# A change to a kernel

A Trainium2 kernel in Tile. Each change is traced through the code before it is run; then its result is given, and at the end why.

## The inputs

From the reference program:

~~~python
D_MODEL = 1024
BATCH = 1
SEQ = 512
DEPTH = 2
GRID_W = 64
CTX_LEN = 256
D_MIX = D_MODEL
HEAD_DIM = 64
D_ATT = D_MIX // 4
D_RWKV = D_MIX // 4
D_POOL = D_MIX // 4
D_FOUR = D_MIX - D_ATT - D_RWKV - D_POOL
N_Q_HEADS = D_ATT // HEAD_DIM
N_KV_HEADS = 2
D_KV = N_KV_HEADS * HEAD_DIM
N_RWKV_HEADS = D_RWKV // HEAD_DIM
POOL_WINDOWS = (2, 4, 8, 16)
N_POOL_GROUPS = 4
POOL_GROUP = D_POOL // N_POOL_GROUPS
N_FOUR_GROUPS = 4
FOUR_GROUP = D_FOUR // N_FOUR_GROUPS
DECAY_RANK = 32
ICL_RANK = 32
GATE_RANK = 64
D_FF = 2816
Q_BLOCK = 128
ROPE_THETA = 10000.0
LN_EPS = 1e-5
QK_EPS = 1e-6
GN_EPS = 64e-5
N_SUB = 3
DEEPNORM_ALPHA = (2 * DEPTH) ** 0.25
DEEPNORM_BETA = (8 * DEPTH) ** -0.25
SPLIT_SIZES = (D_ATT, D_KV, D_KV, D_RWKV, D_RWKV, D_RWKV, D_RWKV, D_POOL, D_FOUR)
D_IN = D_ATT + 2 * D_KV + 4 * D_RWKV + D_POOL + D_FOUR
kernel_name = "hybrid_headgroup_dit_block"
F32 = jnp.float32
~~~

The reference program's inputs, by name, type and shape:

~~~text
x: float32 [1, 512, 1024]
c: float32 [1, 1024]
ctx: float32 [1, 256, 1024]
c_ctx: float32 [1024]
w_mod: float32 [2, 1024, 9216]
b_mod: float32 [2, 9216]
ln_g: float32 [2, 3, 1024]
ln_b: float32 [2, 3, 1024]
w_ffn_in: float32 [2, 2, 1024, 5632]
w_ffn_out: float32 [2, 2, 2816, 1024]
w_in: float32 [2, 1024, 2048]
q_norm_g: float32 [2, 64]
k_norm_g: float32 [2, 64]
rwkv_mu: float32 [2, 6, 256]
decay_w0: float32 [2, 2, 256]
decay_w1: float32 [2, 2, 256, 32]
decay_w2: float32 [2, 2, 32, 256]
icl_a0: float32 [2, 2, 256]
icl_a1: float32 [2, 2, 256, 32]
icl_a2: float32 [2, 2, 32, 256]
gate_g1: float32 [2, 256, 64]
gate_g2: float32 [2, 64, 256]
k_k: float32 [2, 256]
k_a: float32 [2, 256]
r_k: float32 [2, 4, 64]
gn_g: float32 [2, 256]
gn_b: float32 [2, 256]
pool_w: float32 [2, 4, 64, 64]
pool_scale: float32 [2, 256]
fourier_w: float32 [2, 256, 256]
w_out: float32 [2, 1024, 1024]
~~~

## The kernel

This version passes the check below. Parts that the changes do not touch are left out, as marked.

~~~python
import math
from contextlib import ExitStack
import numpy as np
import concourse.bass as bass
import concourse.tile as tile
from concourse import mybir
from concourse.masks import make_identity
F32 = mybir.dt.float32
F32R = mybir.dt.float32r
BF16 = mybir.dt.bfloat16
AF = mybir.ActivationFunctionType
ALU = mybir.AluOpType
AX = mybir.AxisListType
PSUM = bass.MemoryType.PSUM
DRAM = bass.MemoryType.DRAM
D = 1024
SEQ = 512
CTX = 256
DEPTH = 2
# ... lines 20 to 22 left out
ALPHA = (2 * DEPTH) ** 0.25
# ... lines 24 to 27 left out
NTOK = {"L": SEQ, "C": CTX}
TILES = {"L": (0, 1, 2, 3), "C": (4, 5)}
TOK0 = {"L": CTX, "C": 0}
GRID_W = 64
MID = (5, 7)
BUFS = {"q": 33, "f": 4, "w": 8, "raw": 4}
class K:
    def __init__(self, ctx, tc, A):
        self.tc, self.nc, self.A = tc, tc.nc, A
        self.ctx = ctx
        self.const = ctx.enter_context(tc.tile_pool(name="const", bufs=1))
        self.sb = ctx.enter_context(tc.tile_pool(name="sb", bufs=1))
        self.small = ctx.enter_context(tc.tile_pool(name="small", bufs=1))
        self.dram = ctx.enter_context(tc.tile_pool(name="dram", bufs=1, space=DRAM))
# ... lines 42 to 44 left out
        self.gate = {}
        self.res = {}
        nc = self.nc
        self.ident = self.const.tile([128, 128], F32, name="ident")
# ... lines 49 to 54 left out
        self.half = self.const.tile([128, 1], F32, name="half")
        nc.vector.memset(self.half[:], 0.5)
    def nm(self, base):
        self.uid += 1
        return f"{base}_{self.uid}"
    def slot(self, shape, dt=F32, name="q", tag="q"):
        return self.sb.tile(shape, dt, tag=tag, name=self.nm(name), bufs=BUFS[tag])
    def sm(self, shape, name, bufs=2, dt=F32):
        return self.small.tile(shape, dt, tag=name, name=self.nm(name), bufs=bufs)
    def ps(self, shape, name="ps", tag="ps"):
        return self.psum.tile(shape, F32, tag=tag, name=self.nm(name), bufs=self.psum_bufs[tag])
# ... lines 66 to 71 left out
    def unit(self, src):
        nc = self.nc
        raw = self.slot([128, 1024], name="raw", tag="raw")
        nc.sync.dma_start(raw[:], src)
        hi = self.slot([128, 1024], F32R, "whi", "w")
        lo = self.slot([128, 1024], F32R, "wlo", "w")
        nc.scalar.copy(hi[:], raw[:])
        nc.vector.tensor_tensor(lo[:], raw[:], hi[:].bitcast(F32), op=ALU.subtract)
        return hi, lo
    def split(self, hi, lo, src):
        self.nc.scalar.copy(hi, src)
        self.nc.vector.tensor_tensor(lo, src, hi.bitcast(F32), op=ALU.subtract)
    def mm3(self, out, st, mv, start, stop):
        nc = self.nc
        nc.tensor.matmul(out, st[0], mv[0], start=start, stop=False)
        nc.tensor.matmul(out, st[0], mv[1], start=False, stop=False)
        nc.tensor.matmul(out, st[1], mv[0], start=False, stop=stop)
# ... lines 89 to 96 left out
    def first_load(self):
# ... lines 98 to 121 left out
        for s in range(2):
            t = self.scrow["LC"[s]] = self.slot([128, 1024], name="scrow")
            for half in range(2):
                p = self.ps([128, 512], "srp")
                for k in range(4):
                    kk = half * 4 + k
# ... lines 128 to 136 left out
        self.load_x("C")
    def first_cols(self, k, s):
# ... lines 139 to 147 left out
        elif s == "L":
# ... lines 149 to 152 left out
            row = self.slot([2, 256], name="rfirst", tag="f")
            nc.scalar.copy(row[:], p[0:2, 0:256])
            for x in range(2):
                nc.tensor.transpose(p[:, 256 + 2 * x:258 + 2 * x], row[:, x * 128:(x + 1) * 128], self.ident[0:2, 0:2])
            nc.vector.tensor_tensor(c[:, :, :, k], p[:, 256:260].rearrange("p (x s) -> p x s", x=2),
                                    b[:, :, k, None].to_broadcast([128, 2, 2]), op=ALU.add)
    def mod_alloc(self, l, sub, streams="LC"):
        nc = self.nc
        b = self.sm([128, 24], "bmod", bufs=3)
        nc.sync.dma_start(b[:], self.A["b_mod"][l, :, sub * 24:(sub + 1) * 24])
        for s in streams:
            self.mod[l, sub, s] = self.sm([128, 24], f"mod{s}", bufs=3)
        self.mod[l, sub, "b"] = b
    def mod_chunk(self, l, sub, i, streams="LC"):
# ... lines 167 to 174 left out
    def mod_tasks(self, l, sub, plan):
        return [(lambda i=i: self.mod_chunk(l, sub, i, [s for s in plan if i < plan[s]]))
                for i in range(max(plan.values()))]
    def mod_finish(self, l, sub, s, n=24, a=0):
        m = self.mod[l, sub, s]
        self.nc.vector.tensor_tensor(m[:, a:n], m[:, a:n], self.mod[l, sub, "b"][:, a:n], op=ALU.add)
# ... lines 181 to 195 stand in the diff
        m = self.mod[l, sub, s]
        gp = self.sm([128, 8], f"gp{s}", bufs=2)
        bp = self.sm([128, 8], f"bp{s}", bufs=2)
        nc.vector.tensor_scalar(gp[:], m[:, 8:16], 1.0, None, op0=ALU.add)
        if ln is None:
            nc.vector.tensor_copy(bp[:], m[:, 0:8])
        else:
            gc = self.sm([128, 2, 8], "lncol", bufs=2)
            nc.sync.dma_start(gc[:], self.A["ln_cols"][ln[0], ln[1]])
            nc.vector.tensor_tensor(bp[:], gp[:], gc[:, 1], op=ALU.mult)
            nc.vector.tensor_tensor(bp[:], bp[:], m[:, 0:8], op=ALU.add)
            nc.vector.tensor_tensor(gp[:], gp[:], gc[:, 0], op=ALU.mult)
        return gp, bp
    def load_x(self, s):
        for i, t in enumerate(TILES[s]):
            self.res[t] = self.slot([128, 1024], name="res")
            self.nc.sync.dma_start(self.res[t][:], self.A["x" if s == "L" else "ctx"][i * 128:(i + 1) * 128, :])
    def to_h(self, s, gp, bp, before=None):
        nc = self.nc
        n = NTOK[s]
        per = 1024 // n
        h = {}
        for k in range(8):
            if k % per == 0:
                hi = self.slot([128, per, n], F32R, f"hhi{s}")
                lo = self.slot([128, per, n], F32R, f"hlo{s}")
# ... lines 222 to 224 left out
            for i, t in enumerate(TILES[s]):
                nc.tensor.transpose(p[:, i * 128:(i + 1) * 128], self.res[t][:, k * 128:(k + 1) * 128], self.ident[:])
            nc.scalar.activation(hi[:, k % per], p[:], AF.Identity, scale=gp[:, k:k + 1], bias=bp[:, k:k + 1])
# ... lines 228 to 232 left out
            eng = nc.gpsimd if k % 2 else nc.vector
            eng.tensor_tensor(lo[:, k % per], h32[:], hi[:, k % per].bitcast(F32), op=ALU.subtract)
            h[k] = (hi[:, k % per], lo[:, k % per])
        return h
    def layer_norm(self, t):
        nc = self.nc
        r = self.res[t]
        st = self.sm([128, 2, 6], "bnst", bufs=3)
        mv = self.sm([128, 2], "bnmv", bufs=3)
        rs = self.sm([128, 1], "rstd", bufs=3)
        for i in range(2):
            nc.vector.bn_stats(st[:, i], r[:, i * 512:(i + 1) * 512])
# ... lines 245 to 249 left out
    def rows(self, ln, factor):
        nc = self.nc
        out = []
        for i in range(2):
            t = self.slot([128, 1024], name="abrow")
            nc.sync.dma_start(t[:], self.A["ln_rows"][ln[0], ln[1], i:i + 1].to_broadcast([128, 1024]))
            if factor != 1.0:
                nc.scalar.mul(t[:], t[:], factor)
            out.append(t)
        return out
    def scale_res(self, t, ab):
        nc = self.nc
        r = self.res[t]
        nc.gpsimd.tensor_tensor(r[:], r[:], ab[0][:], op=ALU.mult)
        nc.gpsimd.tensor_tensor(r[:], r[:], ab[1][:], op=ALU.add)
# ... lines 265 to 268 left out
    def unspill(self, t):
        d = self.res[t]
        r = self.slot([128, 1024], name="res")
        self.nc.sync.dma_start(r[:], d[:])
        self.res[t] = r
    def evac(self, p, t, s, dh):
        nc = self.nc
        y = self.slot([128, 512], name="y", tag="f")
        sl = slice(dh * 512, (dh + 1) * 512)
        nc.vector.tensor_tensor(y[:], p[:], self.gate[s][:, sl], op=ALU.mult)
        nc.vector.tensor_tensor(self.res[t][:, sl], self.res[t][:, sl], y[:], op=ALU.add)
# ... lines 280 to 282 left out
    def g1(self, ws, fs, s, h, act, mixed=False, mid=None):
        if mixed:
            parts = [self.g1_out(f, s, act) for f in fs]
            todo = [(a, i, k) for k in range(8) for a in range(len(fs)) for i in range(2)]
        else:
            parts = []
            todo = [(a, i, k) for a in range(len(fs)) for i in range(2) for k in range(8)]
# ... lines 290 to 298 left out
    def g1_out(self, f, s, act):
        n = NTOK[s]
        if s == "L":
            pg, pu = self.ps([128, n], "pg")[:], self.ps([128, n], "pu")[:]
            a = self.slot([128, 2, n], F32R, "actL")
            act[s, f] = (a[:, 0], a[:, 1])
        else:
            p = self.ps([128, 2, n], "pgu")
            pg, pu = p[:, 0], p[:, 1]
# ... lines 308 to 318 left out
    def g2_half(self, l, j, fs, dh, act, streams):
# ... lines 320 to 322 left out
                p[t] = self.ps([128, 512], "py")
        for f in fs:
            if f % 2 == 0:
                u = [x[:].rearrange("p (f d) -> p f d", f=2) for x in self.unit(self.A["w_ffn_out"][l, j, f // 2, dh])]
            for s in streams:
                for i, t in enumerate(TILES[s]):
                    hi, lo = act[s, f]
# ... lines 330 to 335 left out
    def g2_last(self, l, j, fs, act, streams, done):
# ... lines 337 to 341 left out
        for s in streams:
            for i, t in enumerate(TILES[s]):
                c = slice(i * 128, (i + 1) * 128)
                for dh in range(2):
                    p = self.ps([128, 512], "py")
                    for f in fs:
                        hi, lo = act[s, f]
# ... lines 349 to 353 left out
    def ffn(self, l, j, streams, to_h, done, bg=(), pre=None, w01=None):
# ... lines 355 to 380 left out
    def mixer_params(self, l):
        nc, A = self.nc, self.A
        P = {}
# ... lines 384 to 419 left out
        col = P["cols"]
# ... lines 421 to 429 left out
        for fc in range(2):
            src = P["lora1"][:, fc, 0:128].rearrange("p (d t r) -> p d t r", d=2, t=2)
# ... lines 432 to 437 left out
        for fc in range(2):
# ... lines 439 to 441 left out
        for fc in range(2):
# ... lines 443 to 457 left out
    def w_in_qkv(self, l, h, to_h, streams, last):
        nc = self.nc
        us = [[x[:].rearrange("p (k c) -> p k c", k=2) for x in self.unit(self.A["w_qkv"][l, kp])] for kp in range(4)]
        z = {}
        h["L"] = to_h("L")
        for s in streams:
            c0 = 256 if (last and s == "C") else 0
            for i, t in enumerate(TILES[s]):
# ... lines 466 to 470 left out
                for k in range(8):
                    u = us[k // 2]
                    hi, lo = h[s][k]
# ... lines 474 to 482 left out
    def rwkv_in(self, l, h, P, streams, emit):
        nc = self.nc
        e = P["e"]
        R = {}
# ... lines 487 to 492 left out
            def f(s, p):
                n = NTOK[s]
                z, su = R[s, "zu"], R[s, "su"]
                nc.scalar.copy(z[:, fc], p[:])
                nc.vector.tensor_tensor(su[:, fc, 1:n - 1], z[:, fc, 0:n - 2], z[:, fc, 2:n], op=ALU.add)
                nc.vector.tensor_copy(su[:, fc, 0:n:n - 1], z[:, fc, 1:n - 1:n - 3])
            return f
        def sink_mix(name, mi, fc):
            def f(s, p):
                n = NTOK[s]
                o = R[s, name]
                b = self.slot([128, n], name="mixb", tag="f")
                nc.scalar.mul(o[:, fc], p[:], e[:, fc, mi:mi + 1])
                nc.scalar.mul(b[:], p[:], e[:, fc, 6 + mi:7 + mi])
                nc.vector.tensor_tensor(o[:, fc, 1:], o[:, fc, 1:], b[:, :n - 1], op=ALU.add)
                nc.vector.tensor_tensor(o[:, fc, :n - 1], o[:, fc, :n - 1], b[:, 1:], op=ALU.add)
            return f
        for fc in range(2):
            self.w_in_fm(l, 10 + fc, h, streams, sink_u(fc))
        self.lora1(P, R, streams)
        for fc in range(2):
            self.w_in_fm(l, 6 + fc, h, streams, sink_mix("k", 1, fc))
        for fc in range(2):
            self.w_in_fm(l, 8 + fc, h, streams, sink_mix("v", 2, fc))
        self.knorm(P, R, streams)
        for fc in range(2):
            self.w_in_fm(l, 4 + fc, h, [s for s in streams if s in emit], sink_mix("r", 0, fc))
        return R
    def lora1(self, P, R, streams):
# ... lines 522 to 524 left out
        G = Ah[0:64]
# ... lines 526 to 550 left out
    def knorm(self, P, R, streams):
        nc = self.nc
        col = P["cols"]
        nk = self.sm([128, 2, 1], "nkk")
        nc.vector.tensor_scalar(nk[:], col[:, :, 6:7], math.sqrt(0.5), None, op0=ALU.mult)
        for s in streams:
            n = NTOK[s]
            nt = n // 128
# ... lines 559 to 566 left out
            rs = self.sm([128, nt, 4], f"krs{s}")
# ... lines 568 to 575 left out
            for fc in range(2):
                pb = self.ps([128, n], "pkb", "rk")
                nc.tensor.matmul(pb[:], self.chselT[:, fc * 128:(fc + 1) * 128], rT, start=True, stop=True)
                nc.vector.scalar_tensor_tensor(R[s, "kk"][:, fc], k[:, fc], nk[:, fc], pb[:], op0=ALU.mult, op1=ALU.mult)
    def group_decay(self, P, R, s, d, o, emit, first):
# ... lines 581 to 586 left out
        E, En = gb[:, 0], gb[:, 1]
# ... lines 588 to 595 left out
        for fc in range(2):
# ... lines 597 to 604 left out
        for fc in range(2):
# ... lines 606 to 608 left out
        for fc in range(2):
            nc.scalar.activation(ta[:, fc], p[:, fc], AF.Tanh, scale=0.5, bias=e[:, fc, 14 + d:15 + d])
        for fc in range(2):
            nc.scalar.activation(kf[:, fc], ta[:, fc], AF.Identity, scale=e[:, fc, 12:13], bias=e[:, fc, 13:14])
        kd = kf
        kds = R[s, "kds"][:, :, o:o + 256] if emit else None
        if emit and (s, o) not in first:
# ... lines 616 to 619 left out
        return dict(E=E, En=En, ta=ta, kd=kd, pc=pc, kds=late)
    def group_start(self, P, R, s, off, emit, first):
        nc = self.nc
        G = {"s": s, "off": off, "emit": emit}
# ... lines 624 to 629 left out
    def group_pair(self, R, G, cp):
        nc = self.nc
        s, off, emit = G["s"], G["off"], G["emit"]
        nx = 2 if emit else 1
        AR = self.slot([128, 2, 2, 2, 2, 64], name="AR")
        BK = self.slot([128, 2, 2, 2, 2, 64], name="BK", tag="w")
        A = self.slot([128, 32, 32], name="NTX", tag="w")
        NT = A[64:96]
        ch = slice(128 * cp, 128 * cp + 128)
        cq = "p f (c q) -> p f c q"
        mul = lambda o, a, b: nc.vector.tensor_tensor(o, a, b, op=ALU.mult)
        H = {"G": G, "cp": cp, "gram": [], "A": A, "AR": AR}
        for d in range(2):
            D = G["D"][d]
# ... lines 644 to 647 left out
            E, En = [D[n][:, :, ch].rearrange(cq, c=2) for n in ("E", "En")]
            o = off[d]
            kk = nat(R[s, "kk"], o)
# ... lines 651 to 663 left out
            for fc in range(2):
                for c in range(2):
                    for hh in range(2):
                        q = slice(64 * hh, 64 * hh + 64)
# ... lines 668 to 670 left out
            for hh in range(2):
                nc.vector.tensor_tensor(gr[:, 4 * hh:4 * hh + 4, 0:64 * nx], p[hh][:].rearrange("p f c q -> p (f c) q")[:, :, 0:64 * nx],
                                        self.cmask[:, d, None, 0:64 * nx].to_broadcast([128, 4, 64 * nx]), op=ALU.mult)
            for b in range(2):
                q = slice(32 * b, 32 * b + 32)
                nc.scalar.mul(NT[:, :, 16 * b + 8 * d:16 * b + 8 * d + 8].rearrange("p t u -> p u t"), gr[q, :, 32 * b:32 * b + 32], -1.0)
            H["gram"].append(gr)
        T = self.slot([128, 2, 2, 256], name="bkT")
        UV = self.slot([128, 2, 2, 256], name="uv")
        for d in range(2):
            p = self.ps([128, 2, 256], "pbk", "rk")
            for c in range(2):
                for fc in range(2):
                    nc.tensor.transpose(p[:, c, fc * 128:(fc + 1) * 128], BK[:, d, fc, c].rearrange("p x q -> p (x q)"), self.ident[:])
            nc.scalar.copy(T[:, d], p[:])
        p = self.ps([128, 2, 256], "pv", "rk")
        for d in range(2):
            v = R[s, "v"][:, :, off[0] + 128 * cp:off[0] + 128 * cp + 128] if d == 0 else G["vr"][:, :, ch]
            for fc in range(2):
                nc.tensor.transpose(p[:, d, fc * 128:(fc + 1) * 128], v[:, fc], self.ident[:])
        for c in range(2):
            nc.scalar.copy(UV[64:128, :, c], p[64 * c:64 * c + 64])
        H["T"], H["UV"] = T, UV
        if cp:
            for D in G["D"]:
                if D["kds"] is not None:
                    nc.gpsimd.tensor_tensor(D["kds"], D["kds"], D["kd"], op=ALU.add)
        return H
    def group_solve(self, H):
        nc = self.nc
        A = H["A"]
        X1T, XT, NT = A[0:32], A[32:64], A[64:96]
        fl = "p a b -> p (a b)"
        def w(shape, name):
            return self.slot(shape, name=name, tag="w")
        M = w([128, 32, 32], "M")
        nc.vector.transpose(M[0:32].rearrange(fl), NT.rearrange(fl))
        nc.scalar.copy(M[32:64], M[0:32])
        nc.gpsimd.tensor_copy(M[64:96], M[0:32])
        nc.vector.transpose(M[96:128].rearrange(fl), NT.rearrange(fl))
        XS = w([128, 1024], "Xs")
        X, tmp, Pm = XS[:, 0:256].rearrange("p (t i) -> p t i", i=32), XS[:, 256:512], XS[0:32, 512:1024].rearrange("p (u t) -> p u t", t=32)
# ... lines 713 to 724 stand in the diff
        Xb = M[0:32].rearrange("p (x t) u -> p x t u", x=4)
        for x in range(4):
            nc.vector.transpose(Xb[:, x].rearrange(fl), X[32 * x:32 * x + 32].rearrange(fl))
        nc.vector.transpose(X1T.rearrange(fl), XT.rearrange(fl))
        p = self.ps([32, 16, 32], "pm1", "sv")
        for u in range(16):
            nc.tensor.matmul(p[:, u], H["gram"][u // 8][0:32, u % 8, 32:64], X1T[:, :, u], start=True, stop=True)
        nc.scalar.mul(Pm, p[:], -1.0)
        for d in range(2):
            gr = H["gram"][d]
            nc.gpsimd.memset(gr[32:64, :, 0:32], 0.0)
            for b in range(2):
                us = slice(16 * b + 8 * d, 16 * b + 8 * d + 8)
                for x in range(4):
                    eng = nc.gpsimd.tensor_copy if x % 2 else nc.scalar.copy
                    eng(gr[32 * b:32 * b + 32, :, 32 * b + x:32 * b + 32:4], Xb[:, x, :, us].rearrange("p t u -> p u t"))
        p = self.ps([32, 16, 32], "pm2", "sv")
        for u in range(16):
            nc.tensor.matmul(p[:, u].rearrange("p (t x) -> p x t", x=4), Pm[:, u], Xb[:, :, :, 16 + u], start=True, stop=True)
        for d in range(2):
            nc.scalar.copy(H["gram"][d][0:32, :, 32:64], p[:, 8 * d:8 * d + 8])
    def chain(self, R, H, final):
        nc = self.nc
        G, cp = H["G"], H["cp"]
        s, off, emit = G["s"], G["off"], G["emit"]
        nx = 2 if emit else 1
        m = 64 * nx
        for cc in range(2):
            c = 2 * cp + cc
            for d in range(2):
                for fc in range(2):
                    S = self.S[d, fc]
                    AR, T, UV = H["AR"][:, d, fc, cc], H["T"][:, d, cc], H["UV"][:, d, cc]
                    gr = H["gram"][d]
                    PC = G["PC"][d][:, fc, c:c + 1]
                    fsl = slice(fc * 128, fc * 128 + 128)
                    hd = [(slice(fc * 128 + 64 * x, fc * 128 + 64 * x + 64), slice(64 * x, 64 * x + 64), 4 * x + 2 * fc + cc)
                          for x in range(2)]
                    bank = self.ps([128, 3, 128], "pch", "ch")
# ... lines 764 to 767 left out
                    Wz = self.sm([64, 128], "Wz", bufs=4)
                    nc.scalar.copy(Wz[:], z[0:64])
                    if emit:
# ... lines 771 to 775 left out
                    if emit:
                        for fh, h, u in hd:
                            nc.tensor.matmul(z[64:128, h], gr[0:64, u, 64:128], UV[0:64, fh], start=False, stop=(h.start == 64))
                    if not (final and c == 3):
                        SP = self.sm([128, 128], "SP", bufs=4)
                        nc.scalar.mul(SP[:], S, PC)
                        nc.tensor.matmul(pS, T[:, fsl], UV[:, fsl], start=True, stop=True)
                        for fh, h, u in hd:
                            nc.vector.scalar_tensor_tensor(S[h, h], pS[h, h], PC[h], SP[h, h], op0=ALU.mult, op1=ALU.add)
                    if emit:
                        a = off[d] // 64 + (c if d == 0 else 3 - c)
                        Y = R[s, "Y"][64 * (a % 2):64 * (a % 2) + 64, a // 2, fsl]
                        if (s, a, fc) in self.ywritten:
                            nc.vector.tensor_tensor(Y, Y, z[64:128], op=ALU.add)
# ... lines 790 to 807 stand in the diff
        nc.vector.tensor_tensor(dl, st[:, :, 1], st[:, :, 4], op=ALU.subtract)
        nc.vector.tensor_tensor(dl, dl, dl, op=ALU.mult)
        nc.vector.tensor_tensor(var, st[:, :, 2], st[:, :, 5], op=ALU.add)
        nc.vector.tensor_scalar(var, var, 1.0 / 64, GN_EPS, op0=ALU.mult, op1=ALU.add)
# ... lines 812 to 834 stand in the diff
        t1 = self.slot([128, 1024], name="kTqC")
        t2 = self.slot([128, 1024], name="vqC")
        kT, V = t1[:, 0:768], t2[:, 0:768].rearrange("p (t e) -> p t e", t=6)
        F["k"] = kT
        qt = self.slot([128, 2, SEQ], name="qT")
        qT = {"L": [qt[:, 0], qt[:, 1]], "C": [t1[:, 768:1024], t2[:, 768:1024]]}
        for s in streams:
            qon = not (last and s == "C")
            if qon:
                F["q", s] = qT[s]
            for i, t in enumerate(TILES[s]):
# ... lines 846 to 850 left out
                ss = self.sm([128, 6], "qss")
                nc.vector.tensor_reduce(ss[:, 0:nh], sq[:, 0, 0:nh], axis=AX.X, op=ALU.add)
                nc.vector.tensor_scalar(ss[:, 0:nh], ss[:, 0:nh], 1.0 / 64, QK_EPS, op0=ALU.mult, op1=ALU.add)
                nc.gpsimd.tensor_tensor(ss[:, 0:nh], ss[:, 0:nh], self.neghalf[:, 0:nh], op=ALU.pow)
                nc.vector.tensor_tensor(zh, zh, ss[:, 0:nh, None].to_broadcast([128, nh, 64]), op=ALU.mult)
                if qon:
                    zq = zz[:, 0:256].rearrange("p (h e) -> p h e", e=64)
                    nc.vector.tensor_tensor(zq, zq, P["qkg"][:, None, 0:64].to_broadcast([128, 4, 64]), op=ALU.mult)
                zk = zz[:, 256:384].rearrange("p (h e) -> p h e", e=64)
                nc.vector.tensor_tensor(zk, zk, P["qkg"][:, None, 64:128].to_broadcast([128, 2, 64]), op=ALU.mult)
                src = zh
                if s == "L":
                    c2 = self.crope[:, 0, i, None, :].to_broadcast([128, 6, 64])
                    s2 = self.crope[:, 1, i, None, :].to_broadcast([128, 6, 64])
# ... lines 865 to 869 left out
                    src = ro
                p = self.ps([128, 3, 128], "pqT", "ch")
                nc_ = 3 if qon else 1
                for c in range(nc_):
                    nc.tensor.transpose(p[:, c], src[:, 2 * c:2 * c + 2].rearrange("p h e -> p (h e)"), self.ident[:])
                if qon:
                    for x in range(2):
                        nc.scalar.copy(F["q", s][x][:, i * 128:(i + 1) * 128], p[:, x])
                nc.scalar.copy(kT[:, TOK0[s] + i * 128:TOK0[s] + (i + 1) * 128], p[:, nc_ - 1])
                nc.scalar.copy(V[:, t], zz[:, 384:512])
                F["v"][t] = V[:, t]
        return F
    def attend(self, F, s, mix):
        units = [(i, h2, kv) for i in range(NTOK[s] // 128) for h2 in range(2) for kv in range(2)]
        prev = None
        for u in units + [None]:
            E = self.att_soft(F, s, u) if u else None
            if prev:
                self.att_out(F, s, mix, *prev)
            prev = (u, E)
            yield
    def att_soft(self, F, s, unit):
        nc = self.nc
        i, h2, kv = unit
        nk = 768 if s == "L" else 256
        r = slice(64 * kv, 64 * kv + 64)
        E = self.slot([128, nk], name="pexp", tag="f")
        mx = self.sm([128, 6], "mx", bufs=4)
        pieces = [(0, 256), (256, 768)] if nk == 768 else [(0, 256)]
        for x, (a, b) in enumerate(pieces):
            p = self.ps([128, b - a], "psc")
            nc.tensor.matmul(p[:], F["q", s][h2][r, i * 128:(i + 1) * 128], F["k"][r, a:b], start=True, stop=True)
            nc.vector.tensor_tensor_reduce(out=E[:, a:b], in0=p[:], in1=self.zero[:].to_broadcast([128, b - a]), op0=ALU.add, op1=ALU.max, scale=1.0,
                                           scalar=-3.0e38, accum_out=mx[:, x:x + 1])
# ... lines 904 to 910 stand in the diff
        i, h2, kv = unit
        nk = 768 if s == "L" else 256
        keys = [4, 5, 0, 1, 2, 3][:nk // 128]
        pieces = [(0, 256), (256, 768)] if nk == 768 else [(0, 256)]
        ET = self.slot([128, nk], name="pT", tag="f")
        for (a, b) in pieces:
            p = self.ps([128, b - a], "ppT")
            for c in range(a, b, 128):
                nc.tensor.transpose(p[:, c - a:c - a + 128], E[:, c:c + 128], self.ident[:])
            nc.scalar.copy(ET[:, a:b], p[:])
        po = self.ps([128, 128], "po")
        for x, t in enumerate(keys):
            nc.tensor.matmul(po[64 * h2:64 * h2 + 64], F["v"][t][:, 64 * kv:64 * kv + 64], ET[:, x * 128:(x + 1) * 128],
                             start=(x == 0), stop=(x == len(keys) - 1))
        nc.scalar.copy(mix[s][64 * h2:64 * h2 + 64, kv, i * 128:(i + 1) * 128], po[64 * h2:64 * h2 + 64])
    def pool_in(self, l, h, streams):
        nc = self.nc
        Z = {}
        for fc in range(2):
            t = self.slot([128, 1024], name="zpool")
            Z["L", fc] = t[:, 0:528]
            Z["C", fc] = t[:, 528:800]
            for s in streams:
                n = NTOK[s]
                nc.vector.memset(Z[s, fc][:, 0:8], 0.0)
                nc.vector.memset(Z[s, fc][:, n + 8:n + 16], 0.0)
            self.w_in_fm(l, 12 + fc, h, streams, lambda s, p: nc.scalar.copy(Z[s, fc][:, 8:8 + NTOK[s]], p[:]))
        return Z
    def pool_mix(self, P, Z, s, mix):
        nc = self.nc
        n = NTOK[s]
        col = P["cols"]
        for fc in range(2):
            z = Z[s, fc]
            a = self.slot([128, n + 16], name="pa", tag="f")
            b = self.slot([128, n + 16], name="pb", tag="f")
            add = lambda o, x, y: nc.vector.tensor_tensor(o, x, y, op=ALU.add)
            N = n + 16
            add(a[:, 1:N], z[:, 0:N - 1], z[:, 1:N])
            add(b[:, 2:N - 1], a[:, 1:N - 2], a[:, 3:N])
            if fc == 0:
                w = (a, b)
            else:
                add(a[:, 4:N - 3], b[:, 2:N - 5], b[:, 6:N - 1])
                add(b[:, 8:N - 7], a[:, 4:N - 11], a[:, 12:N - 3])
                w = (a, b)
            out = self.slot([128, n], name="pooled", tag="f")
            for x in range(2):
                r = slice(64 * x, 64 * x + 64)
                q = w[x]
                ed = q[r, 8:8 + n].rearrange("p (a b) -> p a b", b=8)[:, ::n // 8 - 1]
                nc.vector.tensor_tensor(ed, ed, self.cpool[r, fc, 0:16].rearrange("p (a b) -> p a b", b=8), op=ALU.mult)
                nc.vector.scalar_tensor_tensor(out[r], q[r, 8:8 + n], self.cpool[r, fc, 16:17], z[r, 8:8 + n],
# ... lines 964 to 970 stand in the diff
        if "C" in streams:
            Z["C"] = self.slot([128, 2, CTX], name="zfC")[:]
        for fc in range(2):
            self.w_in_fm(l, 14 + fc, h, streams, lambda s, p: nc.scalar.copy(Z[s][:, fc], p[:]))
        return Z
    def four_tables(self):
        t = {s: self.slot([128, 1024], name="ftab", tag="f") for s in "LC"}
        self.nc.sync.dma_start(t["L"][:], self.A["k_fL"])
        self.nc.sync.dma_start(t["C"][:, 0:256], self.A["k_fC"])
        return t
    def four_mix(self, P, Z, tabs, s, mix):
        nc = self.nc
        n = NTOK[s]
        m = n // 2
        nt = m // 128
        cs, Zs = P["cs"], Z[s]
        tab = tabs[s][:, 0:nt * 2 * m].rearrange("p (t c) -> p t c", t=nt)
        eo = self.slot([128, 2, 2, m], name="feo", tag="f")
        for x, op in enumerate((ALU.add, ALU.subtract)):
            nc.vector.tensor_tensor(eo[:, x, :, 1:m], Zs[:, :, 1:m], Zs[:, :, n - 1:m:-1], op=op)
        nc.vector.tensor_copy(eo[:, 0, :, 0:1], Zs[:, :, 0:1])
        nc.vector.memset(eo[:, 1, :, 0:1], 0.0)
        y = self.slot([128, 1024], name="fz", tag="f")
        W = tabs["C"][:, 256:256 + 2 * (m + 1)] if s == "L" else y[:, 512:512 + 2 * (m + 1)]
        W = W.rearrange("p (f t) -> p f t", f=2)
        sc = 1.0 / math.sqrt(64.0 * n)
        for x in range(2):
            w = (m + 2 - x) // 2
            nc.vector.tensor_scalar(W[:, :, x::2], Zs[:, :, m:m + 1].to_broadcast([128, 2, w]), sc * (1 - 2 * x), None, op0=ALU.mult)
        for t in range(nt):
            p = self.ps([128, 2, 256], "pfz", "rk")
            for x in range(2):
                for fc in range(2):
                    nc.tensor.matmul(p[:, x], eo[:, x, fc, t * 128:(t + 1) * 128], cs[:, fc, x], start=(fc == 0), stop=(fc == 1))
            nc.scalar.copy(y[:, t * 512:(t + 1) * 512], p[:].rearrange("p x f -> p (x f)"))
        for fc in range(2):
            p = self.ps([128, n], "pf", "ch")
            for g in range(2):
                nc.tensor.matmul(p[:, 0:m + 1], cs[:, g, 0, fc * 128:(fc + 1) * 128], W[:, g], start=(g == 0), stop=False)
            for x in range(2):
                c = (slice(0, m + 1), slice(m + 1, n))[x]
# ... lines 1012 to 1043 stand in the diff
        streams = ["L", "C"]
        emit = ["L"] if last else ["L", "C"]
        self.emit = emit
        both = "C" in emit
        z = self.w_in_qkv(l, h, to_h, streams, last)
        for s in emit:
            for t in TILES[s]:
                self.spill(t)
        P = self.mixer_params(l)
# ... lines 1053 to 1068 stand in the diff
            R["C", "kds"], R["C", "Y"] = t[:, 0], t[:, 1]
# ... lines 1070 to 1086 stand in the diff
                for n in ("kds", "Y"):
                    R["L", n] = self.slot([128, 2, SEQ], name=n + "L")[:]
                R["L", "Y"] = R["L", "Y"].rearrange("p a (b c) -> p (a b) c", c=256)
            g = self.group_start(P, R, s, off, em, first)
            for cp in range(2):
                H = self.group_pair(R, g, cp)
                self.group_solve(H)
                fill(4)
                if prev:
                    with hot():
                        self.chain(R, prev, False)
# ... lines 1098 to 1119 stand in the diff
        return d
    def fetch(self, d):
        t = self.slot(list(d.shape), name="mixback")
        self.nc.sync.dma_start(t[:], d[:])
        return t[:]
def backbone(ctx, tc, A, out):
# ... lines 1126 to 1130 left out
    cols = {}
    def finish(l, sub, plan, ln):
        for s, n in plan.items():
            k.mod_finish(l, sub, s, n)
            cols[s] = k.affine_cols(l, sub, s, ln)
    def to_h(s):
        return k.to_h(s, *cols[s])
    late = []
    def first_h(s):
        si = "LC".index(s)
        h = k.to_h(s, k.cfirst[:, 1, si], k.cfirst[:, 0, si], k.first_cols)
        late.extend(TILES[s])
        if s == "C":
            for t in late:
                nc.scalar.mul(k.res[t][:], k.res[t][:], ALPHA)
        return h
    def next_h(scale):
        def f(s):
            h = to_h(s)
            scale(s)
            return h
        return f
    for l in range(DEPTH):
        last = l == DEPTH - 1
        st = ["L", "C"]
        st2 = ["L"] if last else st
        bg = []
        if l > 0:
            k.mod_rows()
            for s in st:
                k.make_gate(l, 0, s, 0.5)
        else:
            bg += [lambda i=i: k.mod_chunk(0, 0, i, st) for i in range(16, 24)]
            def gates():
                for s in st:
                    k.mod_finish(0, 0, s, 24, 16)
                    k.make_gate(0, 0, s, 0.5)
# ... lines 1168 to 1170 left out
        bg += k.mod_tasks(l, 1, {"L": 24, "C": 16 if last else 24})
        bg += k.mod_tasks(l, 2, {"L": 24} if last else {"L": 24, "C": 24})
        def pre():
            for s in st2:
                k.mod_finish(l, 2, s)
            finish(l, 1, {"L": 24, "C": 16 if last else 24}, (l, 0))
        def scaler(ln):
            ab = {}
            def f(s):
                if not ab:
                    ab[0] = k.rows(ln, ALPHA)
                for t in TILES[s]:
                    k.scale_res(t, ab[0])
# ... lines 1184 to 1197 stand in the diff
        def gates2():
            for s in st2:
                k.make_gate(l, 2, s, 0.5)
        bg.append(gates2)
        pre = None
        if not last:
            k.mod_rows()
            k.mod_alloc(l + 1, 0)
            bg += k.mod_tasks(l + 1, 0, {"L": 24, "C": 24})
            pre = lambda: finish(l + 1, 0, {"L": 24, "C": 24}, (l, 2))
        k.ffn(l, 1, st2, next_h(scaler((l, 1))), ldone, bg, pre)
        if last:
            ab = k.rows((l, 2), 1.0)
            for t in TILES["L"]:
                r = k.res[t]
                nc.vector.tensor_tensor(r[:], r[:], ab[0][:], op=ALU.mult)
                nc.vector.tensor_tensor(r[:], r[:], ab[1][:], op=ALU.add)
# ... lines 1215 to 1217 left out
def tables():
# ... lines 1219 to 1222 left out
    same = (s // 64) == (t // 64)
# ... lines 1224 to 1230 left out
    for a in range(2):
        r = slice(a * 64, a * 64 + 64)
# ... lines 1233 to 1243 left out
    rows = (np.arange(n) // GRID_W).astype(f)
    cols = (np.arange(n) % GRID_W).astype(f)
# ... lines 1246 to 1272 left out
    for st, n in (("L", SEQ), ("C", CTX)):
# ... lines 1274 to 1280 left out
def layout(inp):
    o = {}
    L = DEPTH
# ... lines 1284 to 1307 left out
    mu = inp["rwkv_mu"].reshape(L, 6, 2, 128).transpose(0, 3, 2, 1)
# ... lines 1309 to 1313 left out
    lo = np.concatenate([w1[:, 0], a1[:, 0], w1[:, 1], a1[:, 1], inp["gate_g1"]], 2)
# ... lines 1315 to 1322 left out
def kernel(**inputs):
# ... lines 1324 to 1327 left out
    A = {n: nc.dram_tensor("in_" + n, a.shape, mybir.dt.from_np(a.dtype), kind="ExternalInput").ap() for n, a in arrays.items()}
# ... lines 1329 to 1334 left out
~~~

## The check

Each version is built for the chip and then run in the instruction-level simulator with its race detector on. The run must end, and the outputs must be finite and agree with the reference within bounds. A version can fail by a data race, a semaphore race, a deadlock, NaN or inf, wrong values, a read of memory that it has not written, or a refusal by the build. The simulator fills memory that was never written with NaN and refuses most reads of bytes that still belong to an earlier tile. Tile gives a tile its slot at its first write; tiles of one tag take their slots in the order in which the code first writes them, while other ready work may be reordered; a deadlock over slots is found when the kernel is built.

## Change 1, to the kernel above

~~~diff
--- before.py
+++ after.py
@@ -181,15 +181,14 @@
     def make_gate(self, l, sub, s, factor):
         nc = self.nc
         m = self.mod[l, sub, s]
+        p = self.ps([8, 128], "gps")
+        nc.tensor.transpose(p[:], m[:, 16:24], self.ident[:])
+        row = self.sm([8, 128], "grow", bufs=1)
+        nc.scalar.mul(row[:], p[:], factor)
+        d = self.dram.tile([1, 1024], F32, tag=f"gate{s}", name=self.nm("gate"), bufs=2)
+        nc.sync.dma_start(d[:].rearrange("o (k p) -> (o k) p", k=8), row[:])
         g = self.slot([128, 1024], name="gate")
-        for half in range(2):
-            p = self.ps([128, 512], "gps")
-            for k in range(4):
-                kk = half * 4 + k
-                nc.tensor.matmul(p[:, k * 128:(k + 1) * 128],
-                                 m[:, 16 + kk:17 + kk].to_broadcast([128, 128]), self.ident[:],
-                                 start=True, stop=True)
-            nc.scalar.mul(g[:, half * 512:(half + 1) * 512], p[:], factor)
+        nc.sync.dma_start(g[:], d[:].to_broadcast([128, 1024]))
         self.gate[s] = g
     def affine_cols(self, l, sub, s, ln):
         nc = self.nc
@@ -713,12 +712,13 @@
         nc.gpsimd.memset(XS[:, 0:256], 0.0)
         for x in range(4):
             nc.gpsimd.memset(XS[32 * x:32 * x + 32, x:256:36], 1.0)
+        eng = nc.gpsimd if H["cp"] else nc.vector
         for j in range(31, 0, -1):
             a = j // 4
             tv = tmp[:, 0:(8 - a) * j].rearrange("p (t i) -> p t i", i=j)
-            nc.vector.tensor_tensor(tv, M[:, j:j + 1, 0:j].to_broadcast([128, 8 - a, j]),
-                                    X[:, a:8, j:j + 1].to_broadcast([128, 8 - a, j]), op=ALU.mult)
-            nc.vector.tensor_tensor(X[:, a:8, 0:j], X[:, a:8, 0:j], tv, op=ALU.add)
+            eng.tensor_tensor(tv, M[:, j:j + 1, 0:j].to_broadcast([128, 8 - a, j]),
+                              X[:, a:8, j:j + 1].to_broadcast([128, 8 - a, j]), op=ALU.mult)
+            eng.tensor_tensor(X[:, a:8, 0:j], X[:, a:8, 0:j], tv, op=ALU.add)
         for x in range(4):
             eng = nc.scalar.copy if x % 2 else nc.gpsimd.tensor_copy
             eng(XT[:, :, x::4], X[32 * x:32 * x + 32].rearrange("p t i -> p i t"))
@@ -790,18 +790,17 @@
                         else:
                             nc.scalar.copy(Y, z[64:128])
                             self.ywritten.add((s, a, fc))
-    def rwkv_out(self, P, R, s, mix):
-        nc = self.nc
-        n = NTOK[s]
-        nt = n // 128
+    def rwkv_out(self, P, R, s, mix, tiles, tag):
+        nc = self.nc
         col = P["cols"]
-        Y = R[s, "Y"]
-        ng = 4 * nt
-        gq = self.sm([128, ng * 10], f"gn{s}", bufs=1)
+        ng = 8
+        sel = slice(tiles[0], tiles[1] + 1, tiles[1] - tiles[0])
+        two = lambda ap: ap.rearrange("p (t q) -> p t q", q=128)[:, sel]
+        gq = self.sm([128, ng * 10], "gn", bufs=2)
         st = gq[:, 0:ng * 6].rearrange("p (g c) -> p g c", c=6)
-        Yv = Y.rearrange("p t (h e) -> p (t h) e", h=4)
+        Yv = [R[s, "Y"][:, t, h * 64:h * 64 + 64] for t in tiles for h in range(4)]
         for g in range(ng):
-            nc.vector.bn_stats(st[:, g], Yv[:, g])
+            nc.vector.bn_stats(st[:, g], Yv[g])
         mu, dl, var, rs = [gq[:, ng * (6 + i):ng * (7 + i)] for i in range(4)]
         nc.vector.tensor_tensor(mu, st[:, :, 1], st[:, :, 4], op=ALU.add)
         nc.vector.tensor_scalar(mu, mu, 0.5, None, op0=ALU.mult)
@@ -812,23 +811,23 @@
         nc.vector.scalar_tensor_tensor(var, dl, 0.25, var, op0=ALU.mult, op1=ALU.add)
         nc.gpsimd.tensor_tensor(rs, var, self.neghalf[:, 0:ng], op=ALU.pow)
         for g in range(ng):
-            nc.vector.tensor_scalar(Yv[:, g], Yv[:, g], mu[:, g:g + 1], rs[:, g:g + 1], op0=ALU.subtract, op1=ALU.mult)
-        for fc in range(2):
-            rk = R[s, "kds"][:, fc]
-            nc.vector.tensor_tensor(rk, rk, R[s, "r"][:, fc], op=ALU.mult)
-            pb = self.ps([128, n], "pbon", "ch")
-            nc.tensor.matmul(pb[:], P["rkbo"][:, fc], rk, start=True, stop=True)
-            bv = R[s, "v"][:, fc]
-            nc.vector.tensor_tensor(bv, bv, pb[:], op=ALU.mult)
-            pg = self.ps([128, n], "pgate", "ch")
-            nc.tensor.matmul(pg[:], P["g2"][:, fc * 128:(fc + 1) * 128], R["G"][:, TOK0[s]:TOK0[s] + n], start=True, stop=True)
-            pt = self.ps([128, n], "pyT", "ch")
-            for t in range(nt):
-                nc.tensor.transpose(pt[:, t * 128:(t + 1) * 128], Y[:, t, fc * 128:(fc + 1) * 128], self.ident[:])
-            m = mix[s][:, fc]
+            nc.vector.tensor_scalar(Yv[g], Yv[g], mu[:, g:g + 1], rs[:, g:g + 1], op0=ALU.subtract, op1=ALU.mult)
+        for fc in range(2):
+            rk = two(R[s, "kds"][:, fc])
+            nc.vector.tensor_tensor(rk, rk, two(R[s, "r"][:, fc]), op=ALU.mult)
+            p = self.ps([128, 2, 2, 128], "pbon", tag)
+            pt = self.ps([128, 2, 128], "pyT", tag)
+            pb, pg = p[:, 0], p[:, 1]
+            nc.tensor.matmul(pb, P["rkbo"][:, fc], rk, start=True, stop=True)
+            nc.tensor.matmul(pg, P["g2"][:, fc * 128:(fc + 1) * 128], two(R["G"][:, TOK0[s]:TOK0[s] + NTOK[s]]), start=True, stop=True)
+            bv = two(R[s, "v"][:, fc])
+            nc.vector.tensor_tensor(bv, bv, pb, op=ALU.mult)
+            for i, t in enumerate(tiles):
+                nc.tensor.transpose(pt[:, i], R[s, "Y"][:, t, fc * 128:(fc + 1) * 128], self.ident[:])
+            m = two(mix[:, fc])
             nc.scalar.activation(m, pt[:], AF.Identity, scale=col[:, fc, 11:12], bias=col[:, fc, 12:13])
             nc.vector.tensor_tensor(m, m, bv, op=ALU.add)
-            nc.vector.tensor_tensor(m, m, pg[:], op=ALU.mult)
+            nc.vector.tensor_tensor(m, m, pg, op=ALU.mult)
     def qk_prep(self, P, z, streams, last):
         nc = self.nc
         F = {"v": {}}
@@ -904,7 +903,7 @@
         nc.vector.tensor_scalar(mx[:, 2:3], mx[:, 0:1], mx[:, len(pieces) - 1:len(pieces)], -0.125, op0=ALU.max, op1=ALU.mult)
         nc.scalar.activation(E[:], E[:], AF.Exp, bias=mx[:, 2:3], scale=0.125, accum_out=mx[:, 3:4])
         nc.vector.reciprocal(mx[:, 4:5], mx[:, 3:4])
-        nc.gpsimd.tensor_scalar(E[:], E[:], mx[:, 4:5], None, op0=ALU.mult)
+        nc.scalar.mul(E[:], E[:], mx[:, 4:5])
         return E
     def att_out(self, F, s, mix, unit, E):
         nc = self.nc
@@ -964,7 +963,7 @@
                                                op0=ALU.mult, op1=ALU.subtract)
             p = self.ps([128, n], "ppool")
             nc.tensor.matmul(p[:], self.poolw[:, fc], out[:], start=True, stop=True)
-            nc.scalar.mul(mix[s][:, fc], p[:], col[:, fc, 13:14])
+            nc.scalar.mul(mix[:, fc], p[:], col[:, fc, 13:14])
     def four_in(self, l, h, streams):
         nc = self.nc
         Z = {"L": self.slot([128, 2, SEQ], name="zfL")[:]}
@@ -1012,32 +1011,56 @@
                 for t in range(nt):
                     nc.tensor.matmul(p[:, c], y[:, t * 512 + x * 256 + fc * 128:t * 512 + x * 256 + (fc + 1) * 128], tab[:, t, c],
                                      start=(x == 1 and t == 0), stop=(t == nt - 1))
-            o = mix[s][:, fc]
+            o = mix[:, fc]
             nc.scalar.copy(o[:, 0:m + 1], p[:, 0:m + 1])
             nc.vector.tensor_tensor(o[:, m + 1:n], o[:, m - 1:0:-1], p[:, n - 1:m:-1], op=ALU.subtract)
             nc.vector.tensor_tensor(o[:, 1:m], o[:, 1:m], p[:, m + 1:n], op=ALU.add)
-    def w_out(self, l, mixes, streams, done):
-        nc = self.nc
-        for dh in range(2):
-            us = [[x[:].rearrange("p (k c) -> p k c", k=2) for x in self.unit(self.A["w_out"][l, kp, dh])] for kp in range(4)]
-            for s in streams:
-                for i, t in enumerate(TILES[s]):
-                    hi, lo = self.wo_parts(mixes, s, i, dh)
-                    p = self.ps([128, 512], "pwo", ("ps", "ch")[i % 2])
-                    for k in range(8):
-                        u = us[k // 2]
-                        self.mm3(p[:], (hi[:, k], lo[:, k]), (u[0][:, k % 2], u[1][:, k % 2]), k == 0, k == 7)
-                    self.evac(p, t, s, dh)
-                    if dh == 1:
-                        done(s, t)
-    def wo_parts(self, mixes, s, i, dh):
-        if dh == 0:
-            hi = self.slot([128, 8, 128], F32R, "mhi")
-            lo = self.slot([128, 8, 128], F32R, "mlo")
-            for m in range(4):
-                self.split(hi[:, 2 * m:2 * m + 2], lo[:, 2 * m:2 * m + 2], mixes[m][s][:, :, i * 128:(i + 1) * 128])
-            self.wo[s, i] = (hi, lo)
-        return self.wo[s, i]
+    def wo_split(self, src, parts=None):
+        if parts is None:
+            parts = [self.slot(list(src.shape), F32R, x)[:] for x in ("mhi", "mlo")]
+        self.split(parts[0], parts[1], src)
+        return parts
+    def w_out_units(self, l, dh):
+        return [[x[:].rearrange("p (k c) -> p k c", k=2) for x in self.unit(self.A["w_out"][l, kp, dh])] for kp in range(4)]
+    def w_out_tile(self, us, parts, s, i, dh):
+        p = self.ps([128, 512], "pwo", ("ps", "sv", "ps")[self.wox % 3])
+        self.wox += 1
+        for k in range(8):
+            hi, lo = parts[k // 2][s]
+            c = slice(i * 128, (i + 1) * 128)
+            u = us[k // 2]
+            self.mm3(p[:], (hi[:, k % 2, c], lo[:, k % 2, c]), (u[0][:, k % 2], u[1][:, k % 2]), k == 0, k == 7)
+        self.evac(p, TILES[s][i], s, dh)
+    def w_out(self, l, mixes, both, done, back):
+        parts = [{} for _ in range(4)]
+        us = self.w_out_units(l, 0)
+        self.wox = 0
+        if both:
+            for a, m in ((mixes["fC"], (2, 3)), (mixes["C"], (0, 1))):
+                hi, lo = self.wo_split(a)
+                for x in range(2):
+                    parts[m[x]]["C"] = (hi[:, x], lo[:, x])
+            back("C")
+            self.make_gate(l, 1, "C", 1.0)
+            for i in range(2):
+                self.w_out_tile(us, parts, "C", i, 0)
+        for m in (2, 3, 0):
+            parts[m]["L"] = self.wo_split(self.fetch(mixes["L", m]) if m > 1 else mixes["L", m])
+        back("L")
+        self.make_gate(l, 1, "L", 1.0)
+        q = lambda ap: ap.rearrange("p f (t q) -> p f t q", q=128)
+        src = q(mixes["L", 1])
+        parts[1]["L"] = [self.slot([128, 2, SEQ], F32R, x)[:] for x in ("mhi", "mlo")]
+        dst = [q(x) for x in parts[1]["L"]]
+        for sel in (slice(1, 3), slice(0, 4, 3)):
+            for f in range(2):
+                self.split(dst[0][:, f, sel], dst[1][:, f, sel], src[:, f, sel])
+        for i in (1, 2, 0, 3):
+            self.w_out_tile(us, parts, "L", i, 0)
+        us = self.w_out_units(l, 1)
+        for s, i in [("L", i) for i in (1, 2, 0, 3)] + [("C", i) for i in range(2)] * both:
+            self.w_out_tile(us, parts, s, i, 1)
+            done(s, TILES[s][i])
     def mixer(self, l, to_h, done, last, back=None):
         h = {}
         nc = self.nc
@@ -1053,16 +1076,19 @@
         zp = self.pool_in(l, h, emit)
         F = self.qk_prep(P, z, streams, last)
         zf = self.four_in(l, h, emit)
-        mixes = [{} for _ in range(4)]
-        def mixed(m, f, *a):
-            mixes[m]["L"] = self.slot([128, 2, SEQ], name="mixL")[:]
-            if both:
-                mixes[m]["C"] = self.slot([128, 2, CTX], name="mixC")[:]
+        mixes = {}
+        fm = {s: [self.slot([128, 2, SEQ], name="mixL")[:] for _ in range(2)] if s == "L" else
+              self.slot([128, 2, 2, CTX], name="mixC") for s in emit}
+        for m, f in ((2, lambda s, o: self.pool_mix(P, zp, s, o)), (3, lambda s, o: self.four_mix(P, zf, tabs, s, o))):
+            if m == 3:
+                tabs = self.four_tables()
             for s in emit:
-                f(P, *a, s, mixes[m])
-                mixes[m][s] = self.stash(mixes[m][s], f"mix{m}{s}")
-        mixed(2, self.pool_mix, zp)
-        mixed(3, self.four_mix, zf, self.four_tables())
+                o = fm[s][m - 2] if s == "L" else fm[s][:, m - 2]
+                f(s, o)
+                if s == "L":
+                    mixes["L", m] = self.stash(o, f"mix{m}L")
+        if both:
+            mixes["fC"] = self.stash(fm["C"][:], "mixfC")
         R = self.rwkv_in(l, h, P, streams, emit)
         if both:
             t = self.slot([128, 2, 2, CTX], name="kdsYC")
@@ -1070,17 +1096,18 @@
         first = set()
         self.ywritten = set()
         hot = self.tc.high_priority
-        att = None
         def fill(n):
             for _ in range(n):
-                next(att, None)
-        mixes[0]["L"] = self.slot([128, 2, SEQ], name="mixL")[:]
-        nc.gpsimd.memset(mixes[0]["L"][:, 0, 0:1], 0.0)
+                next(todo, None)
+        att = {"L": self.slot([128, 2, SEQ], name="mixL")[:]}
+        nc.gpsimd.memset(att["L"][:, 0, 0:1], 0.0)
         if both:
             t = self.slot([128, 2, 2, CTX], name="mixC")
             nc.gpsimd.memset(t[:, 0, 0, 0:1], 0.0)
-            mixes[0]["C"], mixes[1]["C"] = t[:, 0], t[:, 1]
-        att = (x for st in emit for x in self.attend(F, st, mixes[0]))
+            mixes["C"] = t[:]
+            att["C"] = t[:, 0]
+        todo = (x for st in emit[::-1] for x in self.attend(F, st, att))
+        mixes["L", 0] = att["L"]
         prev = None
         for s, off, em in (("C", (0, 0), both), ("L", (0, 256), True), ("L", (256, 0), True)):
             if s == "L" and off[0] == 0:
@@ -1098,22 +1125,17 @@
                 prev = H
             if s == "L" and off[0] == 0 and both:
                 with hot():
-                    self.rwkv_out(P, R, "C", mixes[1])
+                    self.rwkv_out(P, R, "C", mixes["C"][:, 1], (0, 1), "ch")
         with hot():
+            rw = mixes["L", 1] = self.slot([128, 2, SEQ], name="mixL")[:]
+            self.rwkv_out(P, R, "L", rw, (1, 2), "rk")
             self.chain(R, prev, True)
-            mixes[1]["L"] = self.slot([128, 2, SEQ], name="mixL")[:]
-            self.rwkv_out(P, R, "L", mixes[1])
+            self.rwkv_out(P, R, "L", rw, (0, 3), "rk")
         fill(100)
-        self.wo = {}
-        for m in (2, 3):
-            for s in emit:
-                mixes[m][s] = self.fetch(mixes[m][s])
-        if back:
-            back()
-        for s in emit:
-            self.make_gate(l, 1, s, 1.0)
-        self.w_out(l, mixes, emit, done)
+        if both:
+            mixes["fC"] = self.fetch(mixes["fC"])
         self.dbg = dict(R=R, mixes=mixes, F=F)
+        self.w_out(l, mixes, both, done, back)
     def stash(self, ap, name):
         d = self.dram.tile(list(ap.shape), F32, tag=name, name=self.nm(name), bufs=1)
         self.nc.sync.dma_start(d[:], ap)
@@ -1184,14 +1206,14 @@
             return f
         k.ffn(l, 0, st, first_h if l == 0 else next_h(scaler((l - 1, 2))), ldone, bg, pre, k.w01 if l == 0 else None)
         k.psum_phase({"ps": 2, "rk": 2, "ch": 3, "sv": 1})
-        def back():
-            for s in st2:
-                cols[s] = k.affine_cols(l, 2, s, (l, 1))
-            ab = k.rows((l, 0), ALPHA)
-            for s in st2:
-                for t in TILES[s]:
-                    k.unspill(t)
-                    k.scale_res(t, ab)
+        ab = {}
+        def back(s):
+            cols[s] = k.affine_cols(l, 2, s, (l, 1))
+            if not ab:
+                ab[0] = k.rows((l, 0), ALPHA)
+            for t in TILES[s]:
+                k.unspill(t)
+                k.scale_res(t, ab[0])
         k.mixer(l, to_h, ldone, last, back)
         k.psum_phase({"ps": 8})
         bg = []
~~~

### Trace

**Step 1. Hunks.**
1. `make_gate`: PE transpose to PSUM `[8,128]`, `grow` (bufs 1), DRAM `gate{s}` (bufs 2), broadcast DMA into `g`.
2. `group_solve`: the 31-step loop moves to GpSimd for `cp == 1`.
3. `rwkv_out`: two token tiles per call; `gn` bufs 2; PSUM `p`, `pt` under `tag`; strided views by `two`.
4. `att_soft`: normalising multiply moves to ScalarE.
5. `pool_mix`, `four_mix`: `mix` is now an AP.
6. `w_out` rewritten: whole-stream splits in tag `q`, PSUM tags ps/sv/ps, `back(s)` and gates per stream.
7. `mixer`: `fm` slots, `mixes` keys, attention order C then L, L `rwkv_out` split around the last `chain`.
8. `back(s)` caches `ab[0]`.

**Step 2. Gate order.** `m[:, 16+k]` at partition p is gate element k·128+p. After the transpose `p[k, p]` holds it, and the DMA writes `d[k*128+p]`. The old code put the same value at `g[:, kk*128+p]`. The output has 8 partitions and 512 bytes, one bank. The transposed input is a plain fp32 SBUF slice. Source broadcast of a DRAM row is legal for a DMA, and `d` is a pool tile, so its read follows its write. Closed.

**Step 3. GpSimd solve.** `M`, `X`, `tmp` are SBUF slots; mult and add only. Trips: j=31, a=7, `tv` 31 elements; j=16, a=4, 64; j=1, a=0, 8; all within 256. Every operand spans partitions 0–127 identically, so each core reads what it wrote. No fault.

**Step 4. Is Y complete for tiles (1,2) before the last chain?** `a = off[d]//64 + (c if d == 0 else 3-c)`, token tile `a//2`.
- Group off (0,256): d=0 gives a=0..3; d=1 gives 7,6,5,4.
- Group off (256,0), cp=0: d=0 gives 4,5 (tile 2); d=1 gives 3,2 (tile 1).
- cp=1: d=0 gives 6,7 (tile 3); d=1 gives 1,0 (tile 0).

The cp=0 chain of that group is traced inside the loop as `self.chain(R, prev, False)` on trip cp=1. Tiles 1 and 2 therefore have both directions when `rwkv_out(..., (1, 2), "rk")` is traced. The final chain writes only tiles 3 and 0. The split matches.

**Step 5. In-place edits of `kds`, `v`.** `rwkv_out` overwrites `kds` and `v` on tiles 1,2. The late add `D["kds"] += D["kd"]` sits in the last `group_pair` (cp=1), traced earlier. The printed lines of `chain` read `H["AR"]`, `T`, `UV`, `gram`, `PC`, `S`, not `R["v"]` or `R["r"]`; lines 764–767 and 771–775 are left out. Each tile is edited in exactly one call: (1,2) then (0,3).

**Step 6. `sel`.** (1,2) → slice(1,3,1); (0,3) → slice(0,4,3), tiles 0 and 3; (0,1) → slice(0,2,1). `pt[:, i]` follows `tiles` in the same order. `Yv` gives 2×4 = 8 = `ng` groups; `gq` is 80 floats; `neghalf[:, 0:8]` is narrower than the former 16.

**Step 7. PSUM in `rwkv_out`.** `p` is 512 fp32, one bank; `pt` 256. `pb` and `pg` share the bank, each with `start=True, stop=True`. The Trainium skill, "PSUM — Partial Sum Buffer", states that a first matmul clears the bank's bits but not its data; `pb` is never accumulated onto afterwards, so it survives. Reads of `pb` and the write of `pg` fall in one tile and are serialised by bank. Tag `rk` has 2 bufs and the call holds exactly `p` and `pt`; both are released without needing another `rk` tile, so fc=1 gets its slots. `chain` uses `ch`. No cycle here.

**Step 8. `att_soft`.** `nc.scalar.mul` with a `[128,1]` pointer has the operand form of an activation scale. `mx[:, 4:5]` is written by `reciprocal` on the line before. Legal, ordered.

**Step 9. Closure `tabs`.** The m=3 lambda reads `tabs`, assigned at `if m == 3` before the call. `four_tables` still loads both tables. For `both`, `fm["C"][:, 0]` is written at m=2 and `[:, 1]` at m=3, then stashed whole: every byte is written, 1024 floats. With `last`, `fm` has only "L".

**Step 10. Slot order of `fm`.** Tile calls: mixL0, mixL1, mixC. First writes: mixL0 (m=2, L), mixC (m=2, C), mixL1 (m=3). Slots go at first write, in code order, so the early calls cost nothing; mixC lives one phase longer, one extra `q` slot at most.

**Step 11. Attention order.** `todo` runs C first (8 units + 1), then L (16 + 1). `fill(100)` drains the rest before `w_out`. `mixes["C"][:, 0]` is filled by `att_out` over i, h2, kv; `[:, 1]` by the C `rwkv_out`. Whole tile written before `wo_split` reads it. `F` is complete from `qk_prep`, so order among streams is free.

**Step 12. `parts` mapping.** `fC` → m 2,3; `C` → m 0,1; `hi[:, x]` is `[128,2,256]`, indexed `[k % 2, c]`. This equals the old `hi[:, 2m + f]` with k = 2m+f. L parts for 2,3 are fetched from DRAM, 0 is `att["L"]`, 1 is split by slices (1:3) and (0::3) for both f, covering four tiles. The stationary operand is 128 contiguous columns of float32r.

**Step 13. Residual and gate before `evac`.** `back("C")` unspills tiles 4,5 before the C `evac`; `back("L")` before the L ones. `self.gate["C"]` stays valid for dh=1. `done` follows the dh=1 `evac`, with dh=0 already added. `ab` is fresh per layer; `scaler` has its own local `ab`; the later `ab = k.rows((l, 2), 1.0)` comes after the last `back`.

**Step 14. Tag `q`, 33 slots, layer 0.** Live at the end of the L splits: C parts 4, L parts 8, residuals 6, gates 2, `ab` 2, sources up to 4 (`att L`, `rw`, fetches) = 26. The RWKV tiles (`kds`, `Y`, `r`, `v`, `G`, `qT`, `kT`, `V`) are released by `rwkv_out` and attention, whose only new `q` write is `rw`, written earlier in code order than any `w_out` slot. So `w_out` allocations wait on work that does not wait on them. The peak of the scan phase depends on left-out lines, 487–492 among them; the change adds no tile to it except `rw`, first written one chain earlier, while `prev` still holds `AR`, `bkT`, `uv`.

**Step 15. Tag `w`, 8 bufs.** `us` for dh=0 needs all 8, once the last `chain` frees `BK`, `NTX`, `M`, `Xs`; those do not depend on `w_out`. dh=1 units wait for the dh=0 L tiles, which need no `w`. `sv` (1 buf) is free after the last `group_solve`.

**Step 16. Space.** `gn` goes from 640+320 bytes to 2×320; `grow` adds 512. Net about +192 bytes per partition; the total cannot be formed from printed lines.

**Step 17. Forecast.** No printed line shows a fault. The riskiest new access is the in-place normalisation of Y tiles 1,2 before the final chain, closed by `a = off[d] // 64 + (c if d == 0 else 3 - c)`, which sends that chain to tiles 3 and 0. Remaining risk, in order: a `q` slot deadlock from the earlier `rw` write, then a small SBUF overflow. A pass is expected.

Verdict before the run: it passes the check (chance of passing: 72 in 100).

### Result

The version passed the check.

## Why change 1 passed

A near version deadlocked:

~~~text
DeadlockException: Deadlock detected!
Tile pcol_2631_18432 (needed by I-18433, InstDMACopy from kernel.py::385) is waiting for a slot of tag 'pcol' of pool 'small' (bufs=1); all of that tag's slots are held by pcol_692_4887.
Tile lncol_2502_17803 (needed by I-17804, InstDMACopy from kernel.py::204) is waiting for a slot of tag 'lncol' of pool 'small' (bufs=2); all of that tag's slots are held by lncol_1934_13556, lncol_1937_13565.
Tile pooled_754_5318 (needed by I-5320, InstTensorScalarPtr from kernel.py::963) is waiting for a slot of tag 'f' of pool 'sb' (bufs=4); all of that tag's slots are held by ftab_747_5307, ftab_748_5308, pa_752_5314, pb_753_5315.
[cut]
~~~

From that version to this one:

~~~diff
--- before.py
+++ after.py
@@ -182,13 +182,12 @@
         nc = self.nc
         m = self.mod[l, sub, s]
+        p = self.ps([8, 128], "gps")
+        nc.tensor.transpose(p[:], m[:, 16:24], self.ident[:])
+        row = self.sm([8, 128], "grow", bufs=1)
+        nc.scalar.mul(row[:], p[:], factor)
+        d = self.dram.tile([1, 1024], F32, tag=f"gate{s}", name=self.nm("gate"), bufs=2)
+        nc.sync.dma_start(d[:].rearrange("o (k p) -> (o k) p", k=8), row[:])
         g = self.slot([128, 1024], name="gate")
-        for half in range(2):
-            p = self.ps([128, 512], "gps")
-            for k in range(4):
-                kk = half * 4 + k
-                nc.tensor.matmul(p[:, k * 128:(k + 1) * 128],
-                                 m[:, 16 + kk:17 + kk].to_broadcast([128, 128]), self.ident[:],
-                                 start=True, stop=True)
-            nc.scalar.mul(g[:, half * 512:(half + 1) * 512], p[:], factor)
+        nc.sync.dma_start(g[:], d[:].to_broadcast([128, 1024]))
         self.gate[s] = g
     def affine_cols(self, l, sub, s, ln):
@@ -1079,8 +1078,9 @@
         zf = self.four_in(l, h, emit)
         mixes = {}
-        tabs = self.four_tables()
         fm = {s: [self.slot([128, 2, SEQ], name="mixL")[:] for _ in range(2)] if s == "L" else
               self.slot([128, 2, 2, CTX], name="mixC") for s in emit}
         for m, f in ((2, lambda s, o: self.pool_mix(P, zp, s, o)), (3, lambda s, o: self.four_mix(P, zf, tabs, s, o))):
+            if m == 3:
+                tabs = self.four_tables()
             for s in emit:
                 o = fm[s][m - 2] if s == "L" else fm[s][:, m - 2]
~~~

The tag that decides between the two versions is `f`, with 4 slots in `BUFS`. In `pool_mix`, `pa`, `pb` and `pooled` are live together, because the instructions that write `out` read `w[x]`, which is `a` or `b`. That is 3 slots. `four_tables` takes 2 `ftab` slots, held until `four_mix` reads them.

A tile gets its slot at its first write, and tiles of one tag are first written in code order; this is the check's stated rule. The line `if m == 3: tabs = self.four_tables()` puts the `ftab` loads after both `pool_mix` calls. The peak is then 3 in `pool_mix`, and 4 in `four_mix` (two `ftab`, `feo`, `fz`). The earlier kernel had the same order: `mixed(2, ...)` came before `self.four_tables()`.

The near version loaded the tables before the loop, needing 2 + 3 = 5 slots. The message shows it: `pooled_754_5318` waits for tag `f`, held by `ftab_747_5307`, `ftab_748_5308`, `pa_752_5314` and `pb_753_5315`. `pa` and `pb` wait for `pooled`. The `ftab` tiles wait for `four_mix`, whose `feo` comes after `pooled` in the same tag. The `pcol` and `lncol` waits are likely downstream of this cycle. The build found the deadlock, so no program existed. The simulator pass settles nothing about the chip (not run).

The trace in hindsight. The forecast was right, but the trace never counted tag `f`, the pool where the near version deadlocked. Step 9 quoted `if m == 3` only as a matter of the closure `tabs` and missed that the line keeps `f` at 4 slots instead of 5. Steps 4, 5 and 12 closed the data risks, and their indices recount correctly. Two steps hold false statements. Step 15 says that the last `chain` frees `BK`, `NTX`, `M` and `Xs`, but `BK` is read only in `group_pair`, `M` and `Xs` only in `group_solve`, and no printed line of `chain` reads `NTX`; the conclusion that tag `w` forms no cycle stands. Step 3 says that each core reads what it wrote, which holds among the loop's own instructions but not for every write before them: the Q7 cores are counted from the operand's start partition, so `nc.gpsimd.memset(XS[32 * x:32 * x + 32, x:256:36], 1.0)` for x above 0 and `nc.gpsimd.tensor_copy(M[64:96], M[0:32])` are written by other cores than those that read these partitions in the loop, and that order needs a semaphore wait, not queue order alone. Step 5 rested on left-out lines of `chain`, step 14 on left-out lines for the scan peak of `q`, step 16 on a total that could not be formed. The pass settles both doubts of step 17: no `q` slot deadlock and no SBUF overflow at build.

To carry over. When a change moves the loading of long-lived tiles relative to a phase that uses the same pool tag, count the tiles of that tag live together at each first write against its `bufs`. Do this for every tag the moved call touches, the small ones included.
